# A change to a kernel

A Trainium2 kernel in raw Bass. Each change is traced through the code before it is run; then its result is given, and at the end why.

## The inputs

From the reference program:

~~~python
D_MODEL = 1024
BATCH = 1
SEQ = 512
DEPTH = 1
DEC_BATCH = 8
DEC_SEQ = 1
PAST_LEN = 4096
PAGE_SIZE = 128
A_HEADS = 8
A_HEAD_DIM = 64
A_WIDTH = A_HEADS * A_HEAD_DIM
DECAY_RANK = 64
ICLR_RANK = 64
GATE_RANK = 128
GN_EPS = 64e-5
B_HEADS = 8
B_HEAD_DIM = 64
B_WIDTH = B_HEADS * B_HEAD_DIM
Q_BLOCK = 128
SHIFT_COLS = 3 * A_WIDTH + DECAY_RANK + ICLR_RANK + GATE_RANK
FOX_COLS = 3 * B_WIDTH + B_HEADS
GATE_COLS = 2 * D_MODEL
IN_COLS = SHIFT_COLS + FOX_COLS + GATE_COLS
A_SPLITS = [A_WIDTH, 2 * A_WIDTH, 3 * A_WIDTH, 3 * A_WIDTH + DECAY_RANK, 3 * A_WIDTH + DECAY_RANK + ICLR_RANK]
PEER_HEADS = 8
PEER_N_KEYS = 128
PEER_N_EXPERTS = PEER_N_KEYS * PEER_N_KEYS
PEER_TOPK = 16
PEER_QDIM = 256
PEER_HALF = PEER_QDIM // 2
PEER_BLOCK = 128
DN_ALPHA = (2.0 * DEPTH) ** 0.25
DN_BETA = (8.0 * DEPTH) ** -0.25
LN_EPS = 1e-5
kernel_name = 'rwkv7_fox_peer_hybrid_step'
~~~

The reference program's inputs, by name, type and shape:

~~~text
x_prompt: float32 [1, 512, 1024]
x_sample: float32 [8, 1, 1024]
cache_k: float32 [1, 320, 128, 8, 64]
cache_v: float32 [1, 320, 128, 8, 64]
cache_logf: float32 [1, 320, 128, 8]
state_wkv: float32 [1, 8, 8, 64, 64]
state_shift: float32 [1, 8, 1792]
page_table: int32 [8, 32]
c_prompt: float32 [1, 1024]
c_sample: float32 [8, 1024]
w_ada: float32 [1, 1024, 6144]
b_ada: float32 [1, 6144]
w_in: float32 [1, 1024, 5384]
mu_shift: float32 [1, 1792]
w0: float32 [1, 512]
w2_decay: float32 [1, 64, 512]
a0: float32 [1, 512]
a2_iclr: float32 [1, 64, 512]
g2_gate: float32 [1, 128, 512]
k_k: float32 [1, 512]
k_a: float32 [1, 512]
r_k: float32 [1, 8, 64]
ln_x_w: float32 [1, 512]
ln_x_b: float32 [1, 512]
b_forget: float32 [1, 8]
w_up_a: float32 [1, 512, 1024]
w_up_b: float32 [1, 512, 1024]
w_o: float32 [1, 1024, 1024]
ln1_g: float32 [1, 1024]
ln1_b: float32 [1, 1024]
peer_wq: float32 [1, 1024, 2048]
peer_keys1: float32 [1, 128, 128]
peer_keys2: float32 [1, 128, 128]
peer_u: float32 [1, 16384, 1024]
peer_v: float32 [1, 16384, 1024]
ln2_g: float32 [1, 1024]
ln2_b: float32 [1, 1024]
~~~

## The kernel

This version passes the check below. Parts that the changes do not touch are left out, as marked.

~~~python
from contextlib import ExitStack
from itertools import chain
import numpy as np
import concourse.bass as bass
from concourse import mybir
P = 128
D = 1024
KD = D // P
T = 512
NT = T // P
NS = 8
TT = T + NS
# ... lines 13 to 15 left out
NC = W // P
SHIFT = 3 * W + 64 + 64 + 128
MS = SHIFT // P
# ... lines 19 to 25 left out
ROW_RING = 12
C = 64
NCH = T // C
NG = NCH // 2
LEVELS = 6
PH = 8
KEYS = 128
TOP = 16
SLOTS = PH * TOP
BLOCK = P // TOP
# ... lines 36 to 38 left out
ALPHA = 2.0 ** 0.25
# ... lines 40 to 45 left out
CONST = {}
# ... lines 47 to 54 left out
CONST_COLS = _at
CONST_B = CONST["causal"][0]
CONST_C = CONST["gmask"][0]
CONST_D = CONST["part"][0]
# ... lines 59 to 64 left out
PAR_ROWS = _at
# ... lines 66 to 69 left out
        at, n = CONST[name]
# ... lines 71 to 84 left out
    rows = np.zeros((NS + 1, NS + 1, P))
    for n in range(NS + 1):
        rows[n, n] = 1.0
# ... lines 88 to 94 left out
    part, block = p % BLOCK, 4 * (p % 32 // BLOCK) + p // 32
# ... lines 96 to 104 left out
(LOAD, PROJ, FOX, SAMPLE, PRE, CHAIN, NORM, OUT, LATE) = range(9)
GROUPS = ((0, 2 * P), (2 * P, 2 * P + NS))
TILES = ((0, 1), (2, 3, NT))
SPAN = 2 * P + NS
MIXES = ([(br, m) for br in "BA" for m in range(KD)],
# ... lines 110 to 114 left out
def layout(buffers, order):
    placed, top = {}, 0
    for i in order:
        name, n, a, b = buffers[i]
        at = 0
        for first, last in sorted((oat, oat + on) for oat, on, oa, ob in placed.values() if oa <= b and a <= ob):
# ... lines 121 to 124 left out
        top = max(top, at + n)
    return placed, top
def place_buffers(buffers, limit):
    def start(seed):
        spread = np.random.RandomState(seed).uniform(0.0, 1.0, (2, len(buffers)))
# ... lines 130 to 132 left out
    for seed in starts[:40]:
        draw, order = np.random.RandomState(seed), start(seed)
        placed, top = layout(buffers, order)
        for _ in range(3000):
# ... lines 137 to 143 left out
            if height <= top:
                placed, top, order = there, height, moved
# ... lines 146 to 152 stand in the diff
    ("logf_rows", 2 * D, LOAD, LOAD), ("prefix", 2 * D, LOAD, LOAD), ("page_tot", 64, LOAD, LOAD),
# ... lines 154 to 160 stand in the diff
    ("qs", W, PROJ, SAMPLE), ("ks", W, PROJ, SAMPLE), ("vs", W, PROJ, CHAIN), ("bf", 16, LOAD, PROJ),
    ("qb", NS * W, PROJ, SAMPLE), ("pages", RING * W, PROJ, CHAIN), ("scores", H * 256, PROJ, CHAIN),
    ("bias", H * 256, LOAD, SAMPLE), ("small", 585, SAMPLE, SAMPLE), ("pn_rows", NS * H, SAMPLE, CHAIN),
# ... lines 164 to 170 stand in the diff
    ("vm", 2 * W, CHAIN, CHAIN),
    ("g", 2 * H * P, CHAIN, CHAIN), ("bkn", 2 * NC * P, CHAIN, CHAIN), ("uv", 3 * W, CHAIN, CHAIN),
# ... lines 173 to 187 stand in the diff
SUMS_AT = {0: 0, 2: 1, 3: 2}
# ... lines 189 to 204 stand in the diff
    names = [f"u{g}{br}{m}" for br, m in MIXES[g]]
    names += [f"wo{g}_{u}_{t}" for u in range(4) for t in TILES[g]]
    for t in TILES[g]:
# ... lines 208 to 214 left out
def psum_jobs():
# ... lines 216 to 218 left out
    def fixed(bank, name):
        jobs.append((name, bank))
# ... lines 221 to 285 left out
            ring(f"oc{n}", f"st{n}")
            early(gp, point + 2)
# ... lines 288 to 309 stand in the diff
        fixed(2, f"it{n}")
        if n == ASK_SAMPLE // TOP:
            fixed(2, "tg")
# ... lines 313 to 320 left out
    for name, bank in jobs:
# ... lines 322 to 338 left out
MIX_AT = 55
OUT_AT = 102
NORM_AT = (152, 160, 168)
# ... lines 342 to 349 left out
def hybrid_step(nc, x_prompt, x_sample, cache_k, cache_v, cache_logf, state_wkv, state_shift, page_table,
# ... lines 351 to 365 left out
    PLACE_IN_RING = {what: i for i, what in enumerate(GATHERS)}
# ... lines 367 to 369 left out
    with ctx:
# ... lines 371 to 375 left out
        def buf(name):
            at, n, _, _ = PLACE[name]
            return arena[:, at:at + n]
        def const(name):
            at, n = CONST[name]
            part, base = (("const", 0) if at < CONST_B else ("const_b", CONST_B) if at < CONST_C else
# ... lines 382 to 384 left out
        rows = const("rows").rearrange("p (n q) -> p n q", n=NS + 1)
        fold = const("fold")
        eye = const("eye").rearrange("p (b t) -> p b t", b=NS)
        stats = buf("stats")
        par = buf("par")[:, 0:PAR_ROWS]
        par_more = buf("par")[:, PAR_ROWS:PAR_ROWS + 24]
        one_minus_mu, one_minus_ka = par_more[:, 0:MS], par_more[:, MS:MS + NC]
# ... lines 392 to 394 left out
        def blocks(name, n):
            return buf(name).rearrange("p (n x) -> p n x", n=n)
        h_t = blocks("h_t", KD)
# ... lines 398 to 404 stand in the diff
        f, f2 = buf("f"), buf("f2")
        qb, pages = blocks("qb", NS), blocks("pages", RING)
        scores = blocks("scores", H)
# ... lines 408 to 413 left out
        kk, sig, iclr, t1, gate = (blocks(x, NC) for x in ("kk", "sig", "iclr", "t1", "gate"))
        bk = buf("bk").rearrange("p (c n x) -> p c n x", c=NC, n=NCH)
        rk = buf("rk").rearrange("p (c n x) -> p c n x", c=NC, n=NCH)
        lam = blocks("lam", NC)
        svec = buf("svec").rearrange("p (i c b) -> p i c b", i=6, c=NC)
        g = buf("g").rearrange("p (n h x) -> p n h x", n=2, h=H)
        bkn = buf("bkn").rearrange("p (n c x) -> p n c x", n=2, c=NC)
# ... lines 421 to 427 stand in the diff
        bc, ln, x2 = blocks("bc", 3), blocks("ln", 2), buf("x2")
        x1, h2, h2_t = blocks("x1", NT), blocks("h2", 5), mixed
        x1_s = buf("b_out")[0:NS, 0:D]
        key_t, qp, score_rows = blocks("key_t", 2), buf("qp").rearrange("p (s e n) -> p s e n", s=2, e=2), blocks("score_rows", 2)
        scratch_s = nc.dram_tensor("scratch_scores", (P, 2048), F32, kind="Internal").ap()
        wlate = [buf("wlate0"), buf("wlate1")]
        idx_u, idx_f, idx_s = buf("idx").bitcast(U32), buf("idx_f"), buf("idx_s").bitcast(U32)
        coef, coef_cols = blocks("coef", 5), buf("coef")
        coef_s, gelu, eps = blocks("coef_s", NS), buf("gelu"), buf("eps")
        hsel, hspread = const("hsel").rearrange("p (c x) -> p c x", c=NC), const("hspread").rearrange("p (c x) -> p c x", c=NC)
        inv_norm = buf("inv_norm")
        gathered, idx_t = blocks("rows", ROW_RING), buf("idx_t").bitcast(U32)
        spread = buf("spread").rearrange("p (s b x) -> p s b x", s=2, b=TOP)
        pick_w, pick_i, sample_scores = blocks("key_rows", 2), blocks("pick_i", 2), buf("o_t")[:, 0:2048]
# ... lines 442 to 444 left out
        vector_step, scalar_step = sem("vector_step"), sem("scalar_step")
# ... lines 446 to 468 left out
        an_in = sem("an_in")
# ... lines 470 to 474 left out
        x2_in, x2_used = sem("x2_in"), sem("x2_used")
        sample_mods_in, last_mods_in = sem("sample_mods_in"), sem("last_mods_in")
        late_in = [sem("late_in0"), sem("late_in1")]
        mixed_ready = sem("mixed_ready")
        first_wo_in = sem("first_wo_in")
        scores_out, scores_in = [sem("scores_out0"), sem("scores_out1")], sem("scores_in")
        blocks_in, ids_ready = sem("blocks_in"), sem("ids_ready")
# ... lines 482 to 486 left out
        lora_ready = sem("lora_ready")
# ... lines 488 to 491 left out
        a_ready = sem("a_ready")
        dev_squares = sem("dev_squares")
        h2_ready = sem("h2_ready")
# ... lines 495 to 506 left out
        var_ready = sem("var_ready")
        root_ready = sem("root_ready")
# ... lines 509 to 513 left out
        row_in = [sem(f"row_in{j}") for j in range(ROW_RING)]
        row_free = [sem(f"row_free{j}") for j in range(ROW_RING)]
# ... lines 516 to 522 left out
        def wait_row(e, what):
            turn, j = divmod(PLACE_IN_RING[what], ROW_RING)
            e.wait_ge(row_in[j], 16 * (turn + 1))
        def wait_used(e, what):
            turn, j = divmod(PLACE_IN_RING[what], ROW_RING)
            e.wait_ge(row_free[j], turn + 1)
        def release(ins, what):
            ins.then_inc(row_free[PLACE_IN_RING[what] % ROW_RING], 1)
# ... lines 531 to 563 left out
        def full(e, job):
            bank, n = JOB[job]
            e.wait_ge(bank_full[bank], n + 1)
# ... lines 567 to 569 left out
        def bank(job):
            return bank_of[JOB[job][0]]
        def make_link(e, step):
            count = [0]
            def link(ins, job=None, signal=None, at=None):
                if job is not None:
                    ins.then_inc(bank_free[JOB[job][0]], 1)
                    e.wait_ge(bank_free[JOB[job][0]], JOB[job][1] + 1)
                elif signal is not None:
                    ins.then_inc(signal, 1)
                    e.wait_ge(signal, at)
                else:
                    count[0] += 1
                    ins.then_inc(step, 1)
                    e.wait_ge(step, count[0])
            def tick(ins):
                count[0] += 1
                ins.then_inc(step, 1)
                return count[0]
# ... lines 589 to 601 left out
        def _(sp):
            def load(dst, src, signal):
                sp.dma_start(dst, src).then_inc(signal, 16)
# ... lines 605 to 667 left out
            sp.wait_ge(phase_end, 3 * (FOX + 1))
# ... lines 669 to 674 left out
            for j in range(8):
                if j == 2:
                    sp.wait_ge(phase_end, 3 * (SAMPLE + 1))
# ... lines 678 to 707 left out
            sp.wait_ge(phase_end, 3 * (PRE + 1))
# ... lines 709 to 743 left out
            sp.wait_ge(phase_end, 3 * (CHAIN + 1))
# ... lines 745 to 747 left out
            load(buf("bc"), scratch_m[8:9, 0:3 * D].to_broadcast([P, 3 * D]), an_in)
            load(ln[:, 0, :], ln1_g.to_broadcast([P, D]), an_in)
# ... lines 750 to 759 stand in the diff
                    gate_rows_of(g, q)
# ... lines 761 to 764 left out
                if g == 0:
                    sp.wait_ge(x2_used, 1)
                    x_rows(1)
                else:
                    late_weights("wo1_1", "wo1_2", "wo1_3")
                    sp.wait_ge(x2_used, 3)
                    x_rows(3)
                    late_weights("wq1_0", "wq1_1")
                    sp.wait_ge(x2_used, 4)
                    x_rows(NT)
                    sp.wait_ge(h2_ready, 4)
                    load(buf("bc")[0:8, :], scratch_m[0:8, 0:3 * D], sample_mods_in)
                    sp.wait_ge(h2_ready, 5)
# ... lines 778 to 781 left out
                for h in range(PH):
                    if h + 2 < PH:
                        late_weights(f"wq{g}_{h + 2}")
                    if g == 0 and h == 2:
                        sp.wait_ge(x2_used, 2)
# ... lines 787 to 806 left out
        def _(pool):
# ... lines 808 to 812 left out
            pool.wait_ge(phase_end, 3 * (LOAD + 1))
            ids = buf("ids_row")[0:1, :].bitcast(I32)
            for past, cache in enumerate((cache_k, cache_v)):
                rows_of = cache.rearrange("l n s h d -> (l n) s (h d)")
                with pool.Fori(0, NS) as b:
                    with pool.Fori(0, PAGES // RING) as g:
                        for half in range(0, RING, 4):
                            four = [pool.value_load(ids[:, ds(b * PAGES + g * RING + half + i, 1)], min_val=0, max_val=POOL - 1)
                                    for i in range(4)]
                            for j, page in enumerate(four, half):
                                pool.wait_ge(page_free[j], b * 4 + g + (1 + 32 * past))
                                pool.dma_start(pages[:, j, :], rows_of[ds(page, 1), :, :].rearrange("o p d -> (o p) d"))\
# ... lines 825 to 830 stand in the diff
                    pool.wait_ge(idx_ready, PH * t + x // TOP + 1)
# ... lines 832 to 837 left out
                if turn:
                    pool.wait_ge(row_free[j], turn)
# ... lines 840 to 842 left out
        def _(pe):
# ... lines 844 to 859 left out
            def turn(out, in_):
# ... lines 861 to 1040 left out
            def quarter_spread(jobs, step):
                banks = [begin(job) for job in jobs]
                for c in range(NC):
                    for j in range(4):
                        ins = mm(banks[j][:, step * c:step * (c + 1)], hspread[32 * j:32 * j + H, c, :],
                                 inv_norm[32 * j:32 * j + H, 0:step], start=True, stop=True)
# ... lines 1047 to 1054 stand in the diff
            pe.wait_ge(lora_ready, 2)
            o = begin("lora_s")
# ... lines 1057 to 1144 left out
            def variance(grp, squares):
                span = GROUPS[grp][1]
                pe.wait_ge(dev_squares, NC * (grp + 1))
                quarter_sums(f"var{grp}", squares, span // 4, span // 4)
            def spread_roots(grp):
                pe.wait_ge(inverse_ready, 2 + grp)
                quarter_spread([f"rs{grp}_{j}" for j in range(4)], GROUPS[grp][1] // 4)
            def up_product(g, q):
# ... lines 1153 to 1157 left out
                if br == "A":
                    pe.wait_ge(a_ready, g + 1)
# ... lines 1160 to 1180 left out
            for gp in range(NG):
                chunks = (2 * gp, 2 * gp + 1)
                for n in chunks:
# ... lines 1184 to 1187 left out
                    for u in range(2):
                        o = begin(f"gm{n}_{u}")
                        for i in range(4):
                            a = HD * u
                            ins = mm(o[:, P * i:P * (i + 1)], bk[a:a + HD, i, n, :], rk[a:a + HD, i, n, :],
                                     start=True, stop=True)
                        end(ins, f"gm{n}_{u}")
# ... lines 1195 to 1201 stand in the diff
                    channels(SUMS_AT[gp])
# ... lines 1203 to 1271 left out
            pe.wait_ge(state_ready, NCH + 1)
# ... lines 1273 to 1277 left out
            end_phase(pe, CHAIN)
            def first_out(u, t):
# ... lines 1280 to 1297 stand in the diff
                ins = turn(o[:, P * i:P * (i + 1)], buf("key_rows")[:, P * i:P * (i + 1)])
            end(ins, "keys")
            def turn_tile(t):
                pe.wait_ge(h2_ready, t + 1)
                for u in range(2):
                    o = begin(f"h2{t}_{u}")
                    for k in range(4):
                        ins = turn(o[:, P * k:P * (k + 1)], h2[:, t, P * (4 * u + k):P * (4 * u + k + 1)])
# ... lines 1306 to 1316 stand in the diff
                        w = late_weight(f"wq0_{h}")
# ... lines 1318 to 1329 left out
            def stage(g, now):
                first, span = GROUPS[g]
                def until(x):
                    while now[0] < x:
                        yield
# ... lines 1335 to 1341 left out
                pe.wait_ge(mixed_ready, g + 1)
# ... lines 1343 to 1353 left out
                for i, t in enumerate(TILES[g]):
# ... lines 1355 to 1357 left out
                    else:
                        pe.wait_ge(h2_ready, t + 1)
# ... lines 1360 to 1404 left out
            def sample_values(h):
# ... lines 1406 to 1410 left out
                wait_row(pe, what)
# ... lines 1412 to 1427 left out
            pe.wait_ge(blocks_in, 16)
# ... lines 1429 to 1451 left out
        def _(act):
            link = make_link(act, scalar_step)
            fn = nc.scalar.activation
            def take(job, out, src, func=ACT.Copy, last=True, **more):
                full(act, job)
                link(fn(out, src, func, **more), job=job if last else None)
# ... lines 1458 to 1498 left out
            for m in range(MS):
                if m % 4 == 0:
# ... lines 1501 to 1507 stand in the diff
                    a = m - m % 4
                    n = min(4, MS - a)
# ... lines 1510 to 1555 left out
            def modulations(js):
                for j in js:
# ... lines 1558 to 1565 stand in the diff
                     bias=param("w0", c, c + 1))
# ... lines 1567 to 1601 left out
            def channels(gp):
                o = bank(f"vt{gp}")[:, 0:4 * NC].rearrange("p (b c e) -> p e c b", b=2, e=2)
                for e in range(2):
                    part = slice(C * e, C * (e + 1))
# ... lines 1606 to 1608 left out
            def gate_sigmoid(g, q):
# ... lines 1610 to 1612 left out
                fn(sg[:, i % 3, 0:span], sg[:, i % 3, 0:span], ACT.Sigmoid).then_inc(sg_ready, 1)
            def square(grp, c, out):
                n = GROUPS[grp][1]
                full(act, f"dev{grp}_{c}")
                link(fn(out, bank(f"dev{grp}_{c}")[:, 0:n], ACT.Square), signal=dev_squares, at=NC * grp + c + 1)
            def roots(grp):
                n = GROUPS[grp][1] // 4
                full(act, f"var{grp}")
                if grp:
                    full(act, f"rs{grp - 1}_{NC - 1}")
                link(fn(inv_norm[:, 0:n], bank(f"var{grp}")[:, 0:n], ACT.Sqrt, scale=1.0 / HD, bias=eps[:, 1:2]), job=f"var{grp}")
                act.sem_inc(roots_ready, 1)
# ... lines 1625 to 1661 left out
                        early(gp, point)
# ... lines 1663 to 1673 stand in the diff
            def turned(t, i):
                for u in range(2):
                    take(f"h2{t}_{u}", h2_t[:, 4 * u:4 * u + 4, P * i:P * (i + 1)],
# ... lines 1677 to 1684 stand in the diff
                    if what == "turn":
                        root(P, 2)
                        turned(1, 1)
                    elif what == "p":
                        if h:
# ... lines 1690 to 1696 stand in the diff
                    while now[0] < x:
                        yield
                span = GROUPS[1][1]
                for q in range(16):
                    yield from until(MIX_AT - 6 + 3 * q)
                    gate_sigmoid(1, q)
                for i, t in enumerate(TILES[1]):
                    yield from until(TURN_AT[i] - 6)
                    root(P if t < NT else NS, t + 1)
                    yield from until(TURN_AT[i])
                    if t < NT:
                        turned(t, i)
                    else:
                        take("h2s", h2_t[:, :, P * i:P * i + NS], bank("h2s")[:, 0:KD * NS].rearrange("p (k b) -> p k b", k=KD))
                for h in range(PH + 1):
                    if h < PH:
                        if h >= 2:
                            full(act, f"s{TILES[1][-1]}_{h - 2}")
                        for e in range(2):
                            yield from until(ASK_AT + 10 * h + 4 * e + 2)
                            take(f"pq1_{2 * h + e}", qp[:, h % 2, e, 0:span], bank(f"pq1_{2 * h + e}")[:, 0:span])
                    if h:
                        yield from until(ASK_AT + 10 * h + 8)
                        part = slice(256 * (h - 1), 256 * h)
                        if h == 1:
                            act.wait_ge(idx_ready, PH)
                        take(f"s2_{h - 1}", buf("ta")[:, part], bank(f"s2_{h - 1}")[:, 0:256])
                        if h >= 3:
                            act.wait_ge(scores_out[(h - 1) % 2], 16 * ((h - 1) // 2))
                        take(f"s3_{h - 1}", score_rows[:, (h - 1) % 2, :], bank(f"s3_{h - 1}")[:, 0:256])
                        take(f"s{NT}_{h - 1}", sample_scores[0:NS, part], bank(f"s{NT}_{h - 1}")[0:NS, 0:256])
            def gate_exp(n):
                act.wait_ge(gate_ready, n + 1)
                t, part = n // PH, slice(TOP * (n % PH), TOP * (n % PH + 1))
                link(fn(coef[:, t, part], coef[:, t, part], ACT.Exp), signal=gate_exps, at=n + 1)
            def gelu_exp(n):
                act.wait_ge(gelu_arg, n + 1)
                part = gelu[:, TOP * (n % 2):TOP * (n % 2 + 1)]
# ... lines 1735 to 1762 left out
        def _(dve):
# ... lines 1764 to 1766 left out
            MUL, ADD, SUB, MAX, MIN = ALU.mult, ALU.add, ALU.subtract, ALU.max, ALU.min
            def along(x, shape, *axes):
                for a in axes:
                    x = x.unsqueeze(a)
                return x.to_broadcast(shape)
            nc.vector.memset(buf("c_t"), 0.0).then_inc(c_zero, 1)
# ... lines 1773 to 1828 left out
            link(stt(f2[0:8, 0:TT], f[0:8, 0:TT], -1.0, f[0:8, 0:TT], MUL, MIN), signal=f_abs, at=1)
            link(nc.vector.memset(prev[:, :, 0:1], 0.0))
# ... lines 1831 to 1837 stand in the diff
                    link(nc.vector.tensor_tensor_scan(f2[0:8, 0:T], ones[0:8, 0:1].to_broadcast([8, T]), f[0:8, 0:T], 0.0,
                                                      MUL, ADD))
# ... lines 1840 to 1847 stand in the diff
            for i in range(NR + 1):
# ... lines 1849 to 1877 left out
            link(ts(sm(201, 265)[0:64, :], ident[0:64, 0:64], sm(200, 201)[0:64, :], None, MUL), signal=diag_ready, at=1)
            full(dve, "max_b")
# ... lines 1880 to 1886 stand in the diff
            dve.wait_ge(exps_ready, 1)
# ... lines 1888 to 1905 left out
            for j in range(NT):
                full(dve, f"nb{j}")
                part = slice(P * j, P * (j + 1))
# ... lines 1909 to 1993 left out
            def gated(grp, c):
# ... lines 1995 to 1997 left out
                if c == NC - 1:
                    dve.sem_inc(a_ready, 1)
            def mix_of(g, q):
                br, m = MIXES[g][q]
                span = GROUPS[g][1]
                slot = (16 * g + q) % 3
                dve.wait_ge(sg_ready, 16 * g + q + 1)
                full(dve, up_job(g, q))
                o = bank(up_job(g, q))[:, 0:span]
                if br == MIXES[g][0][0]:
                    link(tt(mixed[:, m, 0:span], sg[:, slot, 0:span], o, MUL), job=up_job(g, q))
                else:
                    link(tt(sg[:, slot, 0:span], sg[:, slot, 0:span], o, MUL))
                    link(tt(mixed[:, m, 0:span], mixed[:, m, 0:span], sg[:, slot, 0:span], ADD), job=up_job(g, q))
                if q == len(MIXES[g]) - 1:
                    dve.sem_inc(mixed_ready, 1)
# ... lines 2014 to 2033 left out
            for gp in range(NG):
# ... lines 2035 to 2066 left out
                for n in chunks:
# ... lines 2068 to 2076 left out
                            link(nc.vector.memset(removed[a:a + C, n % 3, :, a // C, :], 0.0))
                    link(tt(state, state, along(lam[:, :, n], [P, NC, C], 2), MUL), signal=state_ready, at=n + 2)
# ... lines 2079 to 2084 stand in the diff
            for j in range(4):
                scaled(1, j)
            for c in range(NC):
# ... lines 2088 to 2165 stand in the diff
            spare, cand, grid = field(0, 256), field(256, 256), field(512, 512)
            t1v = field(1024, 32).rearrange("p (e k) -> p e k", e=2)
# ... lines 2168 to 2175 left out
            def choose(t, h):
# ... lines 2177 to 2203 left out
                square, cube = [m, TOP, TOP], [m, 2, TOP, TOP]
# ... lines 2205 to 2245 left out
                tt(coef[:, t, part], cv, cv[:, 0:1].to_broadcast([P, TOP]), SUB).then_inc(gate_ready, 1)
# ... lines 2247 to 2253 left out
                tt(pick_i[:, i % 2, :].rearrange("p (i k) -> p i k", i=BLOCK), along(ids, [P, BLOCK, TOP], 1),
                   along(const("part"), [P, BLOCK, TOP], 2), MUL).then_inc(ids_ready, 1)
# ... lines 2256 to 2290 left out
            def gelu_last(n):
# ... lines 2292 to 2301 left out
                tt(pick_w[:, n % 2, :].rearrange("p (i k) -> p i k", i=BLOCK), along(y, [P, BLOCK, TOP], 1),
                   along(const("half"), [P, BLOCK, TOP], 2), MUL).then_inc(coef_ready, 1)
                yield
            sample_gates = coef[0:NS, NT, :].rearrange("p (h k) -> p h k", h=PH)
            def sample_gates_first():
                link(nc.vector.tensor_copy(smax[0:NS], sample_gates[:, :, 0]))
                tt(sample_gates, sample_gates, along(smax[0:NS], [NS, PH, TOP], 2), SUB).then_inc(sample_args, 1)
                yield
            def sample_gates_last():
# ... lines 2311 to 2317 left out
                tt(sample_gates, sample_gates, along(smax[0:NS], [NS, PH, TOP], 2), MUL).then_inc(top_s_ready, 1)
                yield
            def sample_columns():
# ... lines 2321 to 2330 left out
                nc.vector.tensor_copy(idx_s, smax).then_inc(idx_s_ready, 1)
# ... lines 2332 to 2336 left out
            def sample_dot(h):
                what = ("us", NT, h)
                row = gathered_row(what)
                wait_row(dve, what)
# ... lines 2341 to 2348 left out
                dve.sem_inc(row_free[PLACE_IN_RING[what] % ROW_RING], 1)
# ... lines 2350 to 2360 left out
            def sample_gelu_last():
# ... lines 2362 to 2366 left out
                tt(coef_s, along(gelu[:, 392:400], [P, PH, NS], 2), along(const("owner"), [P, PH, NS], 1), MUL).then_inc(coef_s_ready, 1)
                yield
            def output(t, n):
                dve.wait_ge(last_mods_in, 64)
                for u in range(2):
                    part = slice(512 * u, 512 * (u + 1))
# ... lines 2373 to 2387 left out
                nc.vector.bn_aggr(stats[0:n, 12:14], stats[0:n, 0:12]).then_inc(var_ready, 1)
                yield
                dve.wait_ge(root_ready, at)
# ... lines 2391 to 2399 left out
                tt(x, x, ln[0:n, 1, :], ADD).then_inc(y_ready, 1)
                yield
            def run(*steps):
                for step in steps:
# ... lines 2404 to 2412 stand in the diff
                if n:
                    side = [gelu_first(n - 1), gate_sums(n), gelu_last(n - 1)]
# ... lines 2415 to 2483 left out
~~~

## The check

Each version is built for the chip and then run in the instruction-level simulator with its race detector on. The run must end, and the outputs must be finite and agree with the reference within bounds. A version can fail by a data race, a semaphore race, a deadlock, NaN or inf, wrong values, a read of memory that it has not written, or a refusal by the build. The simulator fills memory that was never written with NaN and refuses most reads of bytes that still belong to an earlier tile.

## Change 1, to the kernel above

~~~diff
--- before.py
+++ after.py
@@ -146,7 +146,7 @@
     raise AssertionError((top, limit))
 BUFFERS = [
     ("const", CONST_B, LOAD, LATE), ("const_b", CONST_C - CONST_B, LOAD, FOX),
-    ("const_c", CONST_D - CONST_C, SAMPLE, NORM), ("inv_norm", P + NS, SAMPLE, NORM), ("const_d", CONST_COLS - CONST_D, LATE, LATE), ("par", PAR_ROWS + 24, LOAD, NORM), ("c_t", KD * 32, LOAD, PRE),
+    ("const_c", CONST_D - CONST_C, SAMPLE, NORM), ("inv_norm", P + NS, SAMPLE, NORM), ("const_d", CONST_COLS - CONST_D, NORM, LATE), ("par", PAR_ROWS + 24, LOAD, NORM), ("c_t", KD * 32, LOAD, PRE),
     ("stats", 16, LOAD, LATE), ("eps", 2, LOAD, LATE),
     ("x_rows", NT * D, LOAD, LOAD), ("xs_rows", D, LOAD, LOAD), ("c_rows", 2 * D, LOAD, LOAD),
     ("par_rows", P, LOAD, LOAD), ("shift_rows", SHIFT, LOAD, LOAD), ("shift_t", MS * NS, LOAD, PROJ),
@@ -154,7 +154,7 @@
     ("ada_t", 16 * 9, LOAD, PROJ), ("ada_rows", 2 * P, LOAD, LOAD), ("h_t", KD * TT, LOAD, FOX), ("gate_rows", 2 * T, FOX, SAMPLE), ("gate_s", 16 * NS, FOX, SAMPLE), ("w_f", KD * H, LOAD, PROJ),
     ("hs_pad", KD * 32, LOAD, FOX), ("srow", 2 * P, PROJ, FOX),
     ("wring0", 4096, LOAD, PRE), ("wring1", 4096, LOAD, PRE), ("wlate0", 2048, CHAIN, LATE), ("wlate1", 2048, CHAIN, LATE),
-    ("mix", MS * TT, PROJ, NORM), ("prev", MS * TT, PROJ, PROJ), ("z9", MS * 9, PROJ, FOX),
+    ("mix_r", NC * TT, PROJ, NORM), ("mix", (MS - NC) * TT, PROJ, CHAIN), ("prev", MS * TT, PROJ, PROJ), ("z9", MS * 9, PROJ, FOX),
     ("shift_out", 512, FOX, SAMPLE),
     ("q_t", NC * T, PROJ, FOX), ("k_t", NC * T, PROJ, FOX), ("v_rows", NT * W, PROJ, FOX),
     ("k_rows", W, FOX, SAMPLE), ("f", TT, PROJ, SAMPLE), ("f2", TT, PROJ, FOX), ("logf_out", NT * H, PROJ, SAMPLE),
@@ -164,7 +164,7 @@
     ("probs", 3 * T, FOX, FOX), ("probs_t", 2 * T, FOX, FOX), ("rowstat", 3 * NT * H, FOX, FOX),
     ("b_out", NC * TT, FOX, LATE),
     ("lora", 512 * 2, LOAD, PRE),
-    ("bk", NC * NCH * P, PRE, OUT), ("rk", NC * NCH * P, PRE, OUT), ("kk", NC * TT, SAMPLE, PRE),
+    ("bk", NC * NCH * P, PRE, NORM), ("rk", NC * NCH * P, PRE, NORM), ("kk", NC * TT, SAMPLE, PRE),
     ("sig", NC * TT, SAMPLE, PRE), ("iclr", NC * TT, SAMPLE, PRE), ("t1", NC * TT, SAMPLE, PRE),
     ("svec", 6 * NC * NS, PRE, PRE), ("shead", 6 * HD, PRE, CHAIN),
     ("wkv", 2048, PRE, OUT), ("wkv_tmp", 2048, CHAIN, OUT), ("gate", NC * TT, SAMPLE, NORM), ("lam", NC * NCH, PRE, CHAIN),
@@ -173,15 +173,15 @@
     ("inv", 2 * NC * C, CHAIN, CHAIN), ("inv_t", 2 * NC * C, CHAIN, CHAIN), ("y", 2 * NC * C, CHAIN, CHAIN),
     ("xt", 2 * NC * C, CHAIN, OUT), ("r_sb", NC * C, CHAIN, CHAIN), ("state", NC * C, CHAIN, CHAIN), ("zeros", NC * C, CHAIN, CHAIN),
     ("o_t", NC * TT, CHAIN, LATE),
-    ("n2", NC * SPAN, NORM, NORM), ("mixed", KD * SPAN, CHAIN, LATE), ("sg", 3 * SPAN, CHAIN, LATE),
+    ("mixed", KD * SPAN, CHAIN, LATE), ("sg", 3 * SPAN, CHAIN, LATE),
     ("x2", D, NORM, LATE), ("bc", 3 * D, NORM, LATE), ("bmod", 2 * 512, SAMPLE, PRE), ("an_rows", 2 * P, SAMPLE, PRE),
-    ("ln", 2 * D, NORM, LATE), ("x1", NT * D, OUT, LATE), ("h2", 5 * D, OUT, LATE),
+    ("ln", 2 * D, NORM, LATE), ("x1", NT * D, NORM, LATE), ("h2", 5 * D, NORM, LATE),
     ("key_t", 2 * P, NORM, LATE), ("key_rows", 2 * P, NORM, LATE),
-    ("qp", 4 * SPAN, LATE, LATE), ("score_rows", 512, LATE, LATE), ("ta", 2048, LATE, LATE), ("tb", 2048, LATE, LATE),
-    ("idx", 5 * SLOTS, LATE, LATE), ("coef", 5 * SLOTS, LATE, LATE), ("top", 1536, LATE, LATE),
-    ("rows", ROW_RING * D, LATE, LATE), ("spread", 2 * TOP * 32, LATE, LATE), ("pick_i", 2 * P, LATE, LATE), ("idx_t", 2 * P, LATE, LATE),
+    ("qp", 4 * SPAN, OUT, LATE), ("score_rows", 512, LATE, LATE), ("ta", 2048, OUT, LATE), ("tb", 2048, LATE, LATE),
+    ("idx", 5 * SLOTS, OUT, LATE), ("coef", 5 * SLOTS, OUT, LATE), ("top", 1536, OUT, LATE),
+    ("rows", ROW_RING * D, LATE, LATE), ("spread", 2 * TOP * 32, LATE, LATE), ("pick_i", 2 * P, OUT, LATE), ("idx_t", 2 * P, LATE, LATE),
     ("ids_row", NS * PAGES, LOAD, CHAIN), ("ids_col", 2, LOAD, LOAD), ("svalue", 32, PRE, CHAIN),
-    ("so_col", 32, CHAIN, CHAIN), ("idx_f", SLOTS, LATE, LATE), ("idx_s", NS, LATE, LATE),
+    ("so_col", 32, CHAIN, CHAIN), ("idx_f", SLOTS, OUT, LATE), ("idx_s", NS, LATE, LATE),
     ("coef_s", NS * NS, LATE, LATE), ("gelu", 448, LATE, LATE),
 ]
 SUMS_DONE = {(1, 0): 2, (1, 4): 3, (2, 1): 4, (2, 5): 5, (3, 3): 6}
@@ -189,16 +189,19 @@
 Z_TURN = (2, 6, 10, 13)
 ROWS_OUT = {4 * u + 1: f"shift{u}" for u in range(4)}
 ROWS_OUT.update({4 * t + 17: f"krows{t}" for t in range(NT)})
-QUERIES = [("p", 0, 0), ("s", 0, 0), ("turn", 1, 0), ("p", 1, 0)]
-for _h in range(1, PH):
+QUERIES = [("p", 0, 0), ("s", 0, 0), ("out", 1, 0), ("p", 0, 1), ("s", 0, 1), ("turn", 1, 0), ("p", 1, 0), ("p", 1, 1), ("s", 1, 0)]
+for _h in range(2, PH):
     QUERIES += [("p", 0, _h), ("s", 1, _h - 1), ("p", 1, _h), ("s", 0, _h)]
 QUERIES.append(("s", 1, PH - 1))
-EAGER = 16
+EAGER = 17
 QUERY_AT = [-1] * EAGER + [3 * _i for _i in range(len(QUERIES) - EAGER)]
 def late_jobs(g):
     if g == 0:
-        names = ["h20_0", "h20_1"]
+        names = []
         for what, t, h in QUERIES:
+            if what == "out":
+                names += [f"wo0_{u}_{t}" for u in (2, 3)]
+                continue
             names += ([f"pq0_{t}_{2 * h}", f"pq0_{t}_{2 * h + 1}"] if what == "p" else [f"s{t}_{h}"] if what == "s"
                       else [f"h2{t}_0", f"h2{t}_1"])
         return names
@@ -288,22 +291,22 @@
     for n in range(2, NS):
         fixed(6 + n % 2, f"vo{n}")
     ring("state", f"vt{NG - 1}")
+    for u in range(4):
+        fixed((4, 5, 7, 3)[u], f"wo0_{u}_0")
     for c in range(NC):
-        fixed(c, f"dev1_{c}")
-    fixed(4, "wo0_0_0")
-    fixed(5, "wo0_1_0")
-    fixed(6, "var1")
-    fixed(7, "wo0_2_0")
-    fixed(3, "wo0_3_0")
+        fixed((0, 1, 2, 6)[c], f"dev1_{c}")
+    fixed(5, "wo0_0_1")
+    fixed(4, "var1")
+    fixed(7, "wo0_1_1")
+    fixed(3, "keys")
+    fixed(4, "h20_0")
+    fixed(3, "h20_1")
     for j in range(4):
         fixed((0, 1, 2, 6)[j], f"rs1_{j}")
-    for u in range(4):
-        fixed((0, 1, 2, 6)[u], f"wo0_{u}_1")
-    fixed(7, "keys")
     names, wide = late_jobs(0), True
     for i, name in enumerate(names):
         wide = wide and name != f"pq0_{QUERIES[EAGER][1]}_{2 * QUERIES[EAGER][2]}"
-        fixed(i % (5 if wide else 2), name)
+        fixed((i + 3) % 5 if wide else i % 2, name)
     for i, name in enumerate(late_jobs(1)):
         fixed(i % 2, name)
     for n in range(HEADS):
@@ -398,7 +401,9 @@
         hs_pad, srow = blocks("hs_pad", KD), blocks("srow", 2)
         c_t = blocks("c_t", KD)
         ada_t = blocks("ada_t", 16)
-        mix = blocks("mix", MS)
+        mix_r, mix = blocks("mix_r", NC), blocks("mix", MS - NC)
+        def shifted_block(m):
+            return mix_r[:, m, :] if m < NC else mix[:, m - NC, :]
         prev = blocks("prev", MS)
         z9 = blocks("z9", MS)
         q_t, k_t, v_rows = blocks("q_t", NC), blocks("k_t", NC), blocks("v_rows", NT)
@@ -421,7 +426,7 @@
         uv = buf("uv").rearrange("p (s h i) -> p s h i", s=3, h=H)
         inv, inv_t, y, xt = (blocks(x, 2 * NC) for x in ("inv", "inv_t", "y", "xt"))
         r_sb, state, o_t = blocks("r_sb", NC), blocks("state", NC), blocks("o_t", NC)
-        n2, mixed, sg = blocks("n2", NC), blocks("mixed", KD), blocks("sg", 3)
+        n2, mixed, sg = buf("x1")[:, 2 * D:2 * D + NC * SPAN].rearrange("p (c t) -> p c t", c=NC), blocks("mixed", KD), blocks("sg", 3)
         so_rows = buf("mixed")[0:8, 0:W]
         gate_rows = blocks("gate_rows", 2)
         scratch_g = nc.dram_tensor("scratch_gates", (P, 16, TT), F32, kind="Internal").ap()
@@ -750,10 +755,9 @@
             load(ln[:, 1, :], ln1_b.to_broadcast([P, D]), an_in)
             load(buf("key_rows")[:, 0:P], peer_keys1.rearrange("l n c -> (l n) c"), key_in)
             load(buf("key_rows")[:, P:2 * P], peer_keys2.rearrange("l n c -> (l n) c"), key_in)
+            load(buf("const_d"), consts[:, CONST_D:CONST_COLS], blocks_in)
             sp.wait_ge(stored, OUTPUTS[0])
             sp.sem_inc(wkv_stored, 1)
-            full(sp, "wo0_3_1")
-            load(buf("const_d"), consts[:, CONST_D:CONST_COLS], blocks_in)
             for g in range(2):
                 for q in range(3 if g else 16, 16):
                     read(sp, up_job(g, q - 3))
@@ -825,6 +829,7 @@
                                     .then_inc(page_loaded[j], 16)
             tables = {"u": peer_u.rearrange("l e d -> (l e) d"), "v": peer_v.rearrange("l e d -> (l e) d")}
             pool.wait_ge(phase_end, 3 * (CHAIN + 1))
+            full(pool, "wo0_3_1")
             for i, (kind, t, x) in enumerate(GATHERS):
                 turn, j = divmod(i, ROW_RING)
                 if kind == "u" and x % TOP == 0:
@@ -1047,8 +1052,8 @@
                         if c == NC - 1:
                             end(ins, jobs[j])
             lora = buf("lora")
-            kinds = [(lora[0:64, 0:512], mix[0:64, 12, :]), (lora[64:128, 0:512], mix[64:128, 12, :]),
-                     (lora[:, 512:1024], mix[:, 13, :])]
+            kinds = [(lora[0:64, 0:512], shifted_block(12)[0:64, :]), (lora[64:128, 0:512], shifted_block(12)[64:128, :]),
+                     (lora[:, 512:1024], shifted_block(13))]
             pe.wait_ge(snew_ready, 1)
             end(product_of(begin("s_new")[:, 0:64], [(ones[0:8, :], sm(8, 72)[0:8, :])]), "s_new")
             pe.wait_ge(lora_in, 48)
@@ -1195,7 +1200,7 @@
                 for m in (range(0, 3) if gp == 0 else range(2 * gp + 1, 2 * gp + 3)):
                     o = begin(f"vw{m}")
                     for c in range(NC):
-                        at = (8 + c) * TT + C * (m - 1)
+                        at = (NC + c) * TT + C * (m - 1)
                         ins = turn(o[:, P * c:P * (c + 1)], vflat[:, at:at + P])
                     end(ins, f"vw{m}")
                 if gp in SUMS_AT:
@@ -1280,18 +1285,15 @@
                 w = first_wo(u)
                 end(product_of(begin(f"wo0_{u}_{t}")[:, 0:256],
                                [(mixed[:, k, P * t:P * (t + 1)], w[:, k // 2, k % 2, :]) for k in range(KD)]), f"wo0_{u}_{t}")
+            pe.wait_ge(mixed_ready, 1)
+            pe.wait_ge(first_wo_in, 128)
+            for u in range(4):
+                first_out(u, 0)
             for c in range(NC):
                 deviation(1, c)
-            pe.wait_ge(mixed_ready, 1)
-            pe.wait_ge(first_wo_in, 128)
-            first_out(0, 0)
-            first_out(1, 0)
-            variance(1, n2[:, :, 0:SPAN])
-            first_out(2, 0)
-            first_out(3, 0)
-            spread_roots(1)
-            for u in range(4):
-                first_out(u, 1)
+            first_out(0, 1)
+            variance(1, n2)
+            first_out(1, 1)
             pe.wait_ge(key_in, 32)
             o = begin("keys")
             for i in range(2):
@@ -1306,11 +1308,15 @@
                     end(ins, f"h2{t}_{u}")
             def first_group(now):
                 turn_tile(0)
+                spread_roots(1)
                 for i, (what, t, h) in enumerate(QUERIES):
                     while now[0] < QUERY_AT[i]:
                         yield
                     if what == "turn":
                         turn_tile(t)
+                    elif what == "out":
+                        first_out(2, t)
+                        first_out(3, t)
                     elif what == "p":
                         if h == 0:
                             read(pe, f"h2{t}_1")
@@ -1501,7 +1507,7 @@
                     n = min(4, MS - m)
                     take(f"zs{m // 4}", srow[0:32 * n, m // 4 % 2, :], bank(f"zs{m // 4}")[0:32 * n, 0:P])
                 o = bank(f"z{m}")
-                take(f"z{m}", mix[:, m, 0:T], o[:, :], last=False, scale=one_minus_mu[:, m:m + 1])
+                take(f"z{m}", shifted_block(m)[:, 0:T], o[:, :], last=False, scale=one_minus_mu[:, m:m + 1])
                 take(f"z{m}", prev[:, m, 1:T], o[:, 0:T - 1], last=False, scale=param("mu_shift", m, m + 1))
                 take(f"z{m}", z9[:, m, 8:9], o[:, T - 1:T])
                 if m in Z_TURN:
@@ -1558,8 +1564,8 @@
                     if j >= 2:
                         act.wait_ge(mod_out[j % 2], 64 * (j // 2))
                     take(f"an{j}", buf("an_rows")[:, P * (j % 2):P * (j % 2 + 1)], bank(f"an{j}")[:, 0:P])
-            link(fn(mix[0:64, 12, :], mix[0:64, 12, :], ACT.Tanh), signal=lora_ready, at=1)
-            link(fn(mix[:, 13, :], mix[:, 13, :], ACT.Sigmoid), signal=lora_ready, at=2)
+            link(fn(shifted_block(12)[0:64, :], shifted_block(12)[0:64, :], ACT.Tanh), signal=lora_ready, at=1)
+            link(fn(shifted_block(13), shifted_block(13), ACT.Sigmoid), signal=lora_ready, at=2)
             lo = bank("lora_s")
             for c in range(NC):
                 take("lora_s", sig[:, c, T:TT], lo[:, NS * c:NS * (c + 1)], ACT.Sigmoid, last=False,
@@ -1663,11 +1669,9 @@
             sums_done(7)
             take("state", buf("xt")[0:64, :], bank("state")[0:64, :])
             channels(NG - 1)
+            full(act, f"rs0_{NC - 1}")
+            link(fn(inv_norm[:, 0:1], eps[:, 1:2], ACT.Sqrt))
             end_phase(act, CHAIN)
-            for c in range(NC):
-                square(1, c, n2[:, c, 0:SPAN])
-            roots(1)
-            take("keys", buf("key_t"), bank("keys")[:, 0:2 * P])
             def root(n, count):
                 act.wait_ge(var_ready, count)
                 link(fn(stats[0:n, 14:15], stats[0:n, 13:14], ACT.Sqrt, bias=eps[0:n, 0:1]), signal=root_ready, at=count)
@@ -1677,8 +1681,13 @@
                          bank(f"h2{t}_{u}")[:, :].rearrange("p (k x) -> p k x", k=4))
             def first_group(now):
                 root(P, 1)
+                for c in range(NC):
+                    square(1, c, n2[:, c, :])
+                roots(1)
+                take("keys", buf("key_t"), bank("keys")[:, 0:2 * P])
                 act.wait_ge(wkv_stored, 1)
                 turned(0, 0)
+                act.wait_ge(a_ready, 2)
                 for i, (what, t, h) in enumerate(QUERIES):
                     while now[0] < QUERY_AT[i]:
                         yield
@@ -1690,7 +1699,7 @@
                             full(act, f"s{t}_{h - 1}")
                         for e in range(2):
                             take(f"pq0_{t}_{2 * h + e}", qp[:, t, e, 0:P], bank(f"pq0_{t}_{2 * h + e}")[:, 0:P])
-                    else:
+                    elif what == "s":
                         take(f"s{t}_{h}", buf("tb" if t else "ta")[:, 256 * h:256 * (h + 1)], bank(f"s{t}_{h}")[:, 0:256])
             def second_group(now):
                 def until(x):
@@ -1831,7 +1840,7 @@
             for m in range(MS):
                 page_dots(96 + 28 * m // MS, 96 + 28 * (m + 1) // MS)
                 read(dve, f"z{m}")
-                link(tt(mix[:, m, 0:T], mix[:, m, 0:T], prev[:, m, 0:T], ADD))
+                link(tt(shifted_block(m)[:, 0:T], shifted_block(m)[:, 0:T], prev[:, m, 0:T], ADD))
                 if m == 11:
                     dve.wait_ge(f_log, 1)
                     link(stt(f[0:8, 0:TT], f[0:8, 0:TT], 0.0, f2[0:8, 0:TT], MIN, SUB), signal=logf_ready, at=1)
@@ -1840,8 +1849,9 @@
                     link(ts(f2[0:8, 0:T], f2[0:8, 0:T], -1.0, None, MUL), signal=forget_sum, at=1)
             read(dve, "zt3")
             link(tt(prev[:, :, T:TT], blocks("shift_t", MS), along(param("mu_shift"), [P, MS, NS], 2), MUL))
-            link(tt(mix[:, :, T:TT], z9[:, :, 0:8], along(one_minus_mu, [P, MS, NS], 2), MUL))
-            link(tt(mix[:, :, T:TT], mix[:, :, T:TT], prev[:, :, T:TT], ADD))
+            for part, a, b in ((mix_r, 0, NC), (mix, NC, MS)):
+                link(tt(part[:, :, T:TT], z9[:, a:b, 0:8], along(one_minus_mu[:, a:b], [P, b - a, NS], 2), MUL))
+                link(tt(part[:, :, T:TT], part[:, :, T:TT], prev[:, a:b, T:TT], ADD))
             end_phase(dve, PROJ)
             stat = buf("rowstat")
             NR = NT * H
@@ -1880,7 +1890,7 @@
             link(nc.vector.tensor_copy(sm(265, 329), bank("max_b")[:, 0:64]), job="max_b")
             link(tt(sm(329, 393), sm(72, 136), sm(265, 329), SUB))
             link(tt(by_pair, by_pair, along(sm(265, 329), [P, 64, PAGES], 2), SUB), signal=shifted, at=1)
-            R, K, V = mix[:, 0:NC, :], mix[:, NC:2 * NC, :], mix[:, 2 * NC:3 * NC, :]
+            R, K, V = mix_r, mix[:, 0:NC, :], mix[:, NC:2 * NC, :]
             whole = [P, NC, TT]
             link(tt(kk, K, along(param("k_k"), whole, 2), MUL))
             link(tt(t1, kk, kk, MUL), signal=squares_ready, at=1)
@@ -2079,6 +2089,81 @@
                     early(gp, 3 * (LEVELS + n % 2))
             dve.wait_ge(heads_out, 48)
             end_phase(dve, CHAIN)
+            norms = [0]
+            tick = link.tick
+            def done(n):
+                dve.wait_ge(vector_step, n)
+            def projected(g, t, u):
+                part = slice(256 * u, 256 * (u + 1))
+                n = P if t < NT else NS
+                full(dve, f"wo{g}_{u}_{t}")
+                o = bank(f"wo{g}_{u}_{t}")[0:n, 0:256]
+                if t < NT:
+                    link(tt(x1[0:n, t, part], o, bc[0:n, 0, part], MUL), job=f"wo{g}_{u}_{t}")
+                else:
+                    link(nc.vector.tensor_copy(x1_s[:, part], o), job=f"wo{g}_{u}_{t}")
+            def normalized(t):
+                n = P if t < NT else NS
+                x = x1[:, t, :] if t < NT else x1_s
+                if t == NT:
+                    dve.wait_ge(sample_mods_in, 16)
+                    link(tt(x, x, bc[0:n, 0, :], MUL))
+                    yield
+                dve.wait_ge(x2_in, 16 * (t + 1))
+                ins = stt(x, x2[0:n, :], ALPHA, x, MUL, ADD)
+                link(ins, signal=x2_used, at=t + 1)
+                yield
+                for u in range(2):
+                    k = tick(nc.vector.bn_stats(stats[0:n, 6 * u:6 * u + 6], x[:, 512 * u:512 * (u + 1)]))
+                    yield
+                done(k)
+                norms[0] += 1
+                at = norms[0]
+                nc.vector.bn_aggr(stats[0:n, 12:14], stats[0:n, 0:12]).then_inc(var_ready, 1)
+                yield
+                dve.wait_ge(root_ready, at)
+                k = tick(nc.vector.reciprocal(stats[0:n, 15:16], stats[0:n, 14:15]))
+                yield
+                done(k)
+                k = tick(ts(x, x, stats[0:n, 12:13], stats[0:n, 15:16], SUB, MUL))
+                yield
+                done(k)
+                k = tick(tt(x, x, ln[0:n, 0, :], MUL))
+                yield
+                done(k)
+                k = tick(tt(x, x, ln[0:n, 1, :], ADD))
+                yield
+                done(k)
+                k = tick(tt(h2[0:n, t, :], x, bc[0:n, 2, :], MUL))
+                yield
+                done(k)
+                link(tt(h2[0:n, t, :], h2[0:n, t, :], bc[0:n, 1, :], ADD), signal=h2_ready, at=t + 1)
+                yield
+            def second_group(now):
+                def until(x):
+                    while now[0] < x:
+                        yield
+                for q in range(len(MIXES[1])):
+                    yield from until(MIX_AT + 3 * q)
+                    if q == 0:
+                        full(dve, f"pq0_1_{2 * PH - 1}")
+                    mix_of(1, q)
+                    yield
+                for u in range(4):
+                    for i, t in enumerate(TILES[1]):
+                        yield from until(OUT_AT + 4 * (len(TILES[1]) * u + i) + 3)
+                        projected(1, t, u)
+                        yield
+                for i, t in enumerate(TILES[1]):
+                    yield from until(NORM_AT[i])
+                    yield from normalized(t)
+            def first_tile(t):
+                for u in range(4):
+                    projected(0, t, u)
+                for _ in normalized(t):
+                    pass
+            dve.wait_ge(an_in, 48)
+            first_tile(0)
             for c in range(NC):
                 deviation(1, c)
             inverse_roots(1)
@@ -2088,78 +2173,6 @@
                 shifted_of(1, c)
             for c in range(NC):
                 gated(1, c)
-            norms = [0]
-            tick = link.tick
-            def done(n):
-                dve.wait_ge(vector_step, n)
-            def stage(g, now):
-                span = GROUPS[g][1]
-                def until(x):
-                    while now[0] < x:
-                        yield
-                for q in range(len(MIXES[g]) if g else 0):
-                    yield from until(MIX_AT + 3 * q)
-                    if q == 0:
-                        full(dve, f"pq0_1_{2 * PH - 1}")
-                    mix_of(g, q)
-                    yield
-                dve.wait_ge(an_in, 48)
-                def projected(t, u):
-                    part = slice(256 * u, 256 * (u + 1))
-                    n = P if t < NT else NS
-                    full(dve, f"wo{g}_{u}_{t}")
-                    o = bank(f"wo{g}_{u}_{t}")[0:n, 0:256]
-                    if t < NT:
-                        link(tt(x1[0:n, t, part], o, bc[0:n, 0, part], MUL), job=f"wo{g}_{u}_{t}")
-                    else:
-                        link(nc.vector.tensor_copy(x1_s[:, part], o), job=f"wo{g}_{u}_{t}")
-                for u in range(4 if g else 0):
-                    for i, t in enumerate(TILES[g]):
-                        yield from until(OUT_AT + 4 * (len(TILES[g]) * u + i) + 3)
-                        projected(t, u)
-                        yield
-                for i, t in enumerate(TILES[g]):
-                    yield from until(NORM_AT[i])
-                    for u in range(0 if g else 4):
-                        projected(t, u)
-                    n = P if t < NT else NS
-                    x = x1[:, t, :] if t < NT else x1_s
-                    if t == NT:
-                        dve.wait_ge(sample_mods_in, 16)
-                        link(tt(x, x, bc[0:n, 0, :], MUL))
-                        yield
-                    dve.wait_ge(x2_in, 16 * (t + 1))
-                    ins = stt(x, x2[0:n, :], ALPHA, x, MUL, ADD)
-                    link(ins, signal=x2_used, at=t + 1)
-                    yield
-                    for u in range(2):
-                        k = tick(nc.vector.bn_stats(stats[0:n, 6 * u:6 * u + 6], x[:, 512 * u:512 * (u + 1)]))
-                        yield
-                    done(k)
-                    norms[0] += 1
-                    at = norms[0]
-                    nc.vector.bn_aggr(stats[0:n, 12:14], stats[0:n, 0:12]).then_inc(var_ready, 1)
-                    yield
-                    dve.wait_ge(root_ready, at)
-                    k = tick(nc.vector.reciprocal(stats[0:n, 15:16], stats[0:n, 14:15]))
-                    yield
-                    done(k)
-                    k = tick(ts(x, x, stats[0:n, 12:13], stats[0:n, 15:16], SUB, MUL))
-                    yield
-                    done(k)
-                    k = tick(tt(x, x, ln[0:n, 0, :], MUL))
-                    yield
-                    done(k)
-                    k = tick(tt(x, x, ln[0:n, 1, :], ADD))
-                    yield
-                    done(k)
-                    k = tick(tt(h2[0:n, t, :], x, bc[0:n, 2, :], MUL))
-                    yield
-                    done(k)
-                    link(tt(h2[0:n, t, :], h2[0:n, t, :], bc[0:n, 1, :], ADD), signal=h2_ready, at=t + 1)
-                    yield
-            for _ in stage(0, [3 * SLOTS]):
-                pass
             top = buf("top")
             def field(at, n):
                 return top[:, at:at + n]
@@ -2404,9 +2417,11 @@
                     for _ in step:
                         pass
             dve.wait_ge(blocks_in, 16)
-            run(choose(0, 0), choose(0, 1))
+            run(choose(0, 0))
+            first_tile(1)
+            run(choose(0, 1))
             now = [0]
-            rest = stage(1, now)
+            rest = second_group(now)
             for n in range(HEADS):
                 t, h = divmod(n, PH)
                 side = [gate_sums(n)]
~~~

### Trace

1. Hunks in diff order:
   - `BUFFERS`: `const_d`, `x1` and `h2` start at NORM. `qp`, `ta`, `idx`, `coef`, `top`, `pick_i` and `idx_f` start at OUT. `bk` and `rk` end at NORM. `mix` splits into `mix_r` (4 blocks, to NORM) and `mix` (10 blocks, to CHAIN). `n2` goes.
   - `QUERIES`, `EAGER`, `late_jobs` and `psum_jobs`: new order and banks.
   - Views: `shifted_block`, and `n2` inside `x1`.
   - SP: `const_d` load is earlier and loses its `full`. Pool gains `full(pool, "wo0_3_1")`.
   - PE: `kinds`, the `vflat` index, the order after CHAIN, and the `"out"` entry.
   - ACT: a Sqrt into `inv_norm[:, 0:1]`, squares after `root(P, 1)`, and a wait for `a_ready` 2.
   - DVE: split `mix` arithmetic, `R, K, V`, `first_tile`, `normalized`, `second_group`.

2. Indices of the split. NC=4 and MS=14. Block 12 becomes `mix[:, 8, :]`, block 13 becomes `mix[:, 9, :]`, and the last index is 9 of 10. V was blocks 8 to 11 and is now 4 to 7, which `(NC + c) * TT` and `mix[:, NC:2 * NC, :]` both give. For c=3, m=8 the transpose covers 7*520+448 to 7*520+576, which spills into block 8 and stays inside 10*520. For c=0, m=0 it begins at 4*520-64, inside block 3. Sample columns use `z9[:, a:b]`, `one_minus_mu[:, a:b]` and `prev[:, a:b]` over (0,4) and (4,14), so all 14 blocks are written. The definition of `vflat` is left out.

3. Does `n2` in `x1` collide with x1 tiles? It covers words 2048 to 3103 of 4096. `first_tile(0)` and `first_tile(1)` write 0 to 2047. Tiles 2 and 3 are written in `second_group`, fed by `wo1` products that PE issues after `variance(1, n2)`. ACT writes `n2` only after `root(P, 1)`, hence after `var_ready`, after DVE's `dve.wait_ge(an_in, 48)`, which SP feeds after `phase_end` 3*(CHAIN+1). So the dead CHAIN buffers below are finished.

4. PSUM order against PE order. Jobs: `wo0_u_0` on 4,5,7,3; `dev1` on 0,1,2,6; `wo0_0_1` on 5; `var1` on 4; `wo0_1_1` on 7; `keys` on 3; `h20_0` on 4; `h20_1` on 3; `rs1` on 0,1,2,6. PE issues four `first_out(u, 0)`, deviations, `first_out(0, 1)`, variance, `first_out(1, 1)`, keys, `turn_tile(0)`, `spread_roots(1)`. The orders agree.

5. Late names with bank (i+3)%5: `pq0_0_0` 3, `pq0_0_1` 4, `s0_0` 0, `wo0_2_1` 1, `wo0_3_1` 2, `pq0_0_2` 3, `pq0_0_3` 4, `s0_1` 0, `h21_0` 1, `h21_1` 2, `pq0_1_0` 3, `pq0_1_1` 4, `pq0_1_2` 0, `pq0_1_3` 1, `s1_0` 2, `pq0_0_4` 3. `QUERIES[17]` is ("p",0,4); its first name is i=27, so the narrow part begins on bank 1, then 0. The list has 34 entries, leaving 17 paced ones. The last entry, `s1_7`, is present once.

6. Can the new pair p(1,1), s(1,0) deadlock? ACT at p(1,1) does `full(act, "s1_0")` before taking `pq0_1_2`. PE issues `pq0_1_2` (bank 0, after ACT took `s0_1`), `pq0_1_3` (bank 1, after `h21_0`), then `s1_0` on bank 2, whose previous user `h21_1` ACT took at the turn. `s1_0` needs only `qp` from p(1,0). PE reaches it without ACT's p(1,1). The wait also keeps `qp[:, 1]` from being overwritten early. At p(0,2), `s0_1` is already full.

7. First tiles as a cycle question. DVE `first_tile(0)` needs `wo0_u_0` and `root_ready` 1; ACT's first post-chain act is `root(P, 1)`. ACT then squares, PE computes `var1`, ACT runs `roots(1)`, takes `keys`, and `h20_1` can begin. DVE meanwhile reaches `deviation(1, c)`. ACT takes `h20` after `wkv_stored`, then waits for `a_ready` 2. That needs `rs1`, which PE issues straight after `turn_tile(0)`, with no need of ACT beyond `roots(1)` and the take of `keys`. No ring forms. `choose(0, 0)` needs `s0_0`. `first_tile(1)` needs `wo0_2_1` and `wo0_3_1` on banks 1 and 2, freed by DVE's use of `rs1`; ACT arrives at `root(P, 2)` after `s0_1`. This closes too. Group 1 counts continue at 3, 4, 5.

8. `h2_t` is `mixed`. `turned(0, 0)` writes columns 0 to 127 while `first_out(2, 1)` and `(3, 1)` are still due. Those read `mixed[:, k, 128:256]`. All `first_out(u, 0)` finished before `h2_ready` 1, since DVE consumed them. `turned(1, 1)` follows `h2_ready` 2, which follows `wo0_3_1`.

9. Lifetimes that now start at OUT. ACT writes `qp` and `ta` after `act.wait_ge(a_ready, 2)`; DVE writes `top`, `idx` and `coef` after `gated(1, c)`. Both follow `rs1`, and PE issued `wo0_1_1` and the `hspread` reads no later than `rs1`. The Trainium skill's tensor engine page says MATMULs complete in program order. Buffers ending at NORM are therefore idle.

10. Is `bk`/`rk` to NORM safe? `gm` reads end in CHAIN. The place that `first_wo(u)` names is left out. If weights for u=2 or 3 lay there, `qp` or `ta` could overwrite them before the `"out"` entry. The printed lines do not show it; the split, with u=0,1 before NORM ends and u=2,3 after, fits weights of two lifetimes. It stays an open risk.

11. LATE buffers. Pool's `full(pool, "wo0_3_1")` precedes every gather into `rows`. `idx_ready` for head 0 now comes before that product, so the wait is needed. It also implies `wkv_stored`, through `read(pe, "h20_1")`. `tb` is first written at `s1_0`, after `h2_ready` 2. `const_d` loads after the CHAIN `phase_end` into a NORM slot.

12. The Sqrt into `inv_norm[:, 0:1]`: PE reads group 0 values in `quarter_spread`, ending with `rs0_3`; `full(act, ...)` waits for that. `eps` lives from LOAD. `roots(1)` later rewrites the column in the same engine after a `link`.

13. SP: `x_rows(1)` waits for `x2_used` 1, given by `first_tile(0)`. `wq0_2` needs the slot of `wq0_0`, released after p(1,0), and p(0,2) is later. `wq0_0` and `wq0_1` together fill two slots. Closed.

14. Space: the total cannot be formed from the printed lines. `n2` and the long life of ten `mix` blocks are saved; `x1` and `h2` live longer.

15. Weighing: no printed line gives a fault. The riskiest new access is the gather into `rows`, closed by `full(pool, "wo0_3_1")`; beside it stands the `qp` write, closed by `act.wait_ge(a_ready, 2)`. Remaining doubt is `first_wo` and placement. The forecast is that the version passes.

Verdict before the run: it passes the check (chance of passing: 76 in 100).

### Result

The version passed the check. It also gave the right result on a Trainium2 chip.

## Why change 1 passed

A near version deadlocked:

~~~text
DeadlockException: Deadlock detected!
simulate(): machine quiescent with 12 timeline(s) still parked — deadlock:
  Core 0: ACT waits for PE, PE waits for ACT.
  The program has branches, so an instruction said to be still to come may never run.
  Core 0: ACT is stuck at I-13553 (Activation, kernel.py:1463): bank_full2 (Sem102) is 64 and must be >= 66. PE I-9725 (Matmult, kernel.py:868) would add 1, but comes 11 instructions after I-9712, where PE is stuck; 36 more instructions would add to it.
[cut]
~~~

From that version to this one:

~~~diff
--- before.py
+++ after.py
@@ -1700,5 +1700,5 @@
                         for e in range(2):
                             take(f"pq0_{t}_{2 * h + e}", qp[:, t, e, 0:P], bank(f"pq0_{t}_{2 * h + e}")[:, 0:P])
-                    else:
+                    elif what == "s":
                         take(f"s{t}_{h}", buf("tb" if t else "ta")[:, 256 * h:256 * (h + 1)], bank(f"s{t}_{h}")[:, 0:256])
             def second_group(now):
~~~

The place most easily broken is the new `("out", 1, 0)` entry of `QUERIES`. PE and ACT walk the same list. For PE the entry means `first_out(2, t)` and `first_out(3, t)`, whose banks DVE drains in `first_tile(1)`; ACT has nothing to do. `elif what == "s":` makes ACT pass over it.

In the near version the branch was a plain `else:`, so ACT treated the entry as `s1_0` and waited for that job. Bank 2 holds `wo0_3_1`, then `h21_1`, then `s1_0`. The message fits: `bank_full2` is 64 and must be >= 66, so the next completion due is `h21_1` and the one after it `s1_0`. PE I-9725, which would add 1, is likely the end of `h21_1`. PE is parked at I-9712, likely in `("s", 0, 1)`, which needs the `qp` that ACT copies in its later `("p", 0, 1)` entry. The message confirms the ring of ACT and PE; it does not name the jobs.

The rule comes from the code: in a list that two in-order streams share, each entry kind must make a stream wait only for jobs whose needs from that stream, direct or through other streams, it has already met. In the passing version ACT's next takes after `s0_0` are `pq0_0_2` and `pq0_0_3`, which PE can issue, and the remaining order closes. The chip run also gave the right result.

The trace in hindsight. The forecast was right. Step 7 decided it: its chain has ACT go from `s0_0` to `s0_1` and `root(P, 2)` without a take for `"out"`, but it never quotes `elif what == "s":`, and step 1 omits that edit. Steps 5 and 6 hold on recount: `wo0_3_1`, `h21_1` and `s1_0` share bank 2, and 34 entries leave 17 paced.

Step 11 is false in "`idx_ready` for head 0 now comes before that product": both follow `s0_0` and no printed line orders them; it may come before.

Steps 10 and 14 rested on left-out lines, the place of `first_wo` and the space total. Step 13's slot release is also not printed. The pass settles the space total and shows no fault from the other two in the runs made.

To carry over. When a new kind of entry is added to a schedule list that several engines walk, follow it through every engine's branches, and check that a trailing `else` does not take it for another kind and wait for a job still to come.
